# A change to a kernel

A Trainium2 kernel in Tile. Each change is traced through the code before it is run; then its result is given, and at the end why.

## The inputs

From the reference program:

~~~python
D_MODEL = 1024
BATCH = 1
SEQ = 512
DEPTH = 1
DEC_BATCH = 8
DEC_SEQ = 4
PAST_LEN = 512
PAGE_SIZE = 128
D_MIX = D_MODEL
H_ATT = 4
ATT_DQ = 64
ATT_KDIM = 2 * ATT_DQ
ATT_DV = D_MIX // 2 // H_ATT
H_ML = 4
ML_DH = D_MIX // 2 // H_ML
FFN_DIM = 2816
NUM_BUCKETS = 32
MAX_DISTANCE = 128
Q_BLOCK = 128
MLSTM_CHUNK = 64
EPS = 1e-6
D_IN = H_ATT * (2 * ATT_KDIM + ATT_DV) + 4 * H_ML * ML_DH + 2 * H_ML
kernel_name = 'hymba_diffattn_mlstm_macaron_step'
_drawn_inputs = setup_inputs
def setup_inputs(seed: int = 0) -> dict:
    key = jax.random.key(seed)
    ks = jax.random.split(key, 24)
    n_pages = PAST_LEN // PAGE_SIZE
    n_used = DEC_BATCH * n_pages
    n_phys = n_used + n_used // 4
    def nrm(k, shape, s):
        return jax.random.normal(k, shape, jnp.float32) * s
    x_prompt = nrm(ks[0], (BATCH, SEQ, D_MODEL), 1.0)
    x_sample = nrm(ks[1], (DEC_BATCH, DEC_SEQ, D_MODEL), 1.0)
    cache_k = nrm(ks[2], (DEPTH, n_phys, PAGE_SIZE, H_ATT, ATT_KDIM), 1.0)
    cache_v = nrm(ks[3], (DEPTH, n_phys, PAGE_SIZE, H_ATT, ATT_DV), 1.0)
    state_C = nrm(ks[4], (DEPTH, DEC_BATCH, H_ML, ML_DH, ML_DH), 0.1)
    state_n = nrm(ks[5], (DEPTH, DEC_BATCH, H_ML, ML_DH), 0.1)
    state_m = nrm(ks[6], (DEPTH, DEC_BATCH, H_ML), 1.0)
    page_table = jax.random.permutation(ks[7], n_phys)[:n_used].reshape(DEC_BATCH, n_pages).astype(jnp.int32)
    rel_bias = nrm(ks[8], (NUM_BUCKETS, H_ATT), 0.5)
    norm_gains = 1.0 + nrm(ks[9], (DEPTH, 6, D_MODEL), 0.05)
    ffn_w_gate = nrm(ks[10], (DEPTH, 2, D_MODEL, FFN_DIM), D_MODEL ** -0.5)
    ffn_w_up = nrm(ks[11], (DEPTH, 2, D_MODEL, FFN_DIM), D_MODEL ** -0.5)
    ffn_w_down = nrm(ks[12], (DEPTH, 2, FFN_DIM, D_MODEL), FFN_DIM ** -0.5)
    w_in = nrm(ks[13], (DEPTH, D_MODEL, D_IN), D_MODEL ** -0.5)
    b_i = nrm(ks[14], (DEPTH, 1, H_ML), 0.1)
    b_f = jnp.linspace(3.0, 6.0, H_ML, dtype=jnp.float32)[None, None, :] + nrm(ks[15], (DEPTH, 1, H_ML), 0.1)
    b_gates = jnp.concatenate([b_i, b_f], axis=1)
    lam_q = nrm(ks[16], (DEPTH, 2, ATT_DQ), 0.1)
    lam_k = nrm(ks[17], (DEPTH, 2, ATT_DQ), 0.1)
    attn_norm = 1.0 + nrm(ks[18], (DEPTH, ATT_DV), 0.05)
    mlstm_norm = 1.0 + nrm(ks[19], (DEPTH, ML_DH), 0.05)
    w_out = nrm(ks[20], (DEPTH, D_MIX, D_MODEL), D_MIX ** -0.5)
    return {'x_prompt': x_prompt, 'x_sample': x_sample, 'cache_k': cache_k, 'cache_v': cache_v,
            'state_C': state_C, 'state_n': state_n, 'state_m': state_m, 'page_table': page_table,
            'rel_bias': rel_bias, 'norm_gains': norm_gains, 'ffn_w_gate': ffn_w_gate, 'ffn_w_up': ffn_w_up,
            'ffn_w_down': ffn_w_down, 'w_in': w_in, 'b_gates': b_gates, 'lam_q': lam_q, 'lam_k': lam_k,
            'attn_norm': attn_norm, 'mlstm_norm': mlstm_norm, 'w_out': w_out}
def setup_inputs(seed=0):
    import zlib
    import numpy as np
    out = dict(_drawn_inputs(seed))
    spreads = {}
    factors = {'lam_q': 8.0, 'lam_k': 15.978, 'mlstm_norm': 2.971, 'attn_norm': 3.76}
    for name, (base, spread) in spreads.items():
        noise = np.random.default_rng([zlib.crc32(name.encode()), seed]).standard_normal(out[name].shape)
        drawn = base * np.exp(spread * noise) if base else spread * noise
        out[name] = __import__('jax').numpy.asarray(drawn.astype(out[name].dtype))
    for name, factor in factors.items():
        out[name] = (out[name] * factor).astype(out[name].dtype)
    return out
~~~

## The kernel

This version passes the check below. Parts that the changes do not touch are left out, as marked.

~~~python
import math
from contextlib import ExitStack
import numpy as np
import concourse.bass as bass
import concourse.tile as tile
from concourse import mybir
from concourse.bass import IndirectOffsetOnAxis
F32 = mybir.dt.float32
F32R = mybir.dt.float32r
I32 = mybir.dt.int32
AF = mybir.ActivationFunctionType
ALU = mybir.AluOpType
AX = mybir.AxisListType
PSUM = bass.MemoryType.PSUM
D = 1024
SEQ = 512
NB = 8
NT = 4
NS = NB * NT
T = SEQ + NS
HA = T // 2
HB = T - HA
BLOCKS = tuple(tuple((c + t, min(128, HA - t)) for t in range(0, HA, 128)) for c in (0, HA))
# ... lines 24 to 28 left out
DQ = 64
FFN = 2816
KT = D // 128
KF = FFN // 128
BAND = slice(128 - NS, 128)
WK = 4
PLAIN = 4
KEEP = 16
# ... lines 37 to 43 stand in the diff
WARM = 15
SETUP = ("t00 t01 t02 t03 t04 h00 h01 a00 h02 w00 a01 t05 h03 a02 t06 t07 m04 h04 w04 w10 d03 h05 h06 a05 m14 "
         "w14 h07 d04 a06 m04 a07 w20 w24 m14 m23 q0 q0 q0 q0 t10 t11 h10 d10 q0 m21 t12 h11 d11 q0 "
         "q1 m21 t13 h12 d12 q0 q1 m21 t14 h13 d13 q0 q1 m21 t15 h14 d14 q1 m21 t16 h15 d15 q1 t17 h16 d16 q1 "
         "h17 d17 q1 s01")
NQ = 2
AHEAD = 3
NBK = 32
# ... lines 52 to 62 left out
class _Pack:
    def __init__(self):
        self.cols = {}
        self.parts = []
        self.w = 0
    def add(self, name, a):
        a = np.asarray(a, np.float32)
        self.cols[name] = (self.w, a.shape[0], a.shape[1])
        self.parts.append((self.w, a))
# ... lines 72 to 118 left out
class _Side:
    def __init__(self):
        self.queues = {}
        self.active = {}
        self.width = {}
# ... lines 124 to 127 left out
    def add(self, name, gen):
        self.queues[name].append(gen)
    def step(self, *names):
        for name in names or self.queues:
            q, act = self.queues[name], self.active[name]
            while q and len(act) < self.width[name]:
                act.append(q.pop(0))
            for g in list(act):
                if next(g, StopIteration) is StopIteration:
                    act.remove(g)
# ... lines 138 to 143 left out
def _take(gen, n):
    for _ in range(n):
        next(gen)
def _run(*gens):
    while gens:
        gens = [g for g in gens if next(g, StopIteration) is not StopIteration]
class _Halves:
    def __init__(self, *tiles):
        self.tiles = tiles
    def __getitem__(self, key):
        p, k, *c = key
        if isinstance(k, slice):
            a, b = k.indices(KT)[:2]
            assert a // WK == (b - 1) // WK
            k, i = slice(a % WK, a % WK + b - a), a // WK
# ... lines 159 to 164 stand in the diff
        self.nc = tc.nc
        self.i = ins
        self.o = outs
        self.ctx = ctx
        self.cb, self.cm, self.cs = _constants()
    def cols(self, half):
        return slice(0, HA) if half == 0 else slice(HA, T)
    def hw(self, half):
        return HA if half == 0 else HB
    def load_raw(self, src, cols):
        nk = src.shape[1]
        t = self.raw.tile([128, 8, 256], F32, name="raw")
        self.nc.sync.dma_start(out=t[:, 0:nk, 0:cols], in_=src)
        return t
    def split(self, raw, nk, c0, pool=None, step=WK, into=None, r0=0):
        wh, wl = into or self.w_tiles(pool)
        w = []
        for k0 in range(0, nk, step):
            n = min(step, nk - k0)
            r = slice(r0 + k0, r0 + k0 + n)
            self.parts(raw[:, k0:k0 + n, c0:c0 + 128], wh[:, r], wl[:, r])
            w += [(wh[:, k, :], wl[:, k, :]) for k in range(r.start, r.stop)]
        return w
    def parts(self, src, high, low):
        self.nc.scalar.copy(out=high, in_=src)
        self.nc.vector.tensor_tensor(out=low, in0=src, in1=high.bitcast(F32), op=ALU.subtract)
    def w_tiles(self, pool=None):
        return [(pool or self.wt).tile([128, KT, 128], F32R, name=name) for name in ("wh", "wl")]
    def mm3(self, ps, w, xh, xl, k0, first, last):
        nc = self.nc
        for k, (wh, wl) in enumerate(w):
# ... lines 196 to 204 left out
    def acc_tile(self, half):
        return self.acc.tile([128, 512], F32, name="acc")[:, 0:self.hw(half)]
    def smp_tile(self, half):
        return self.smp.tile([128, 512], F32, name="smp")[:, 0:self.hw(half)]
    def ps_tile(self):
        return self.aux.tile([128, 512], F32, name="aux")
# ... lines 211 to 218 left out
        ps = self.ps_tile()
        self.nc.tensor.matmul(ps[:, 0:n], lhsT=self.ones, rhs=ss, start=True, stop=True)
        self.rstd_act(ps[:, 0:n], D, out)
    def h_tiles(self, half, ffn=False):
# ... lines 223 to 225 left out
    def h_high(self, half, k, gi, hh, xk=None):
        xk = self.X[:, k, self.cols(half)] if xk is None else xk
        self.nc.scalar.activation(out=hh[:, k, :], in_=xk, func=AF.Copy, scale=self.gain[:, gi * KT + k:gi * KT + k + 1])
    def h_low(self, half, k, gi, hh, hl, xk=None):
# ... lines 230 to 232 left out
    def h_sums(self, hs, half, adder=None):
# ... lines 234 to 236 left out
        for k in range(KT):
            if k == 0:
                sq = ss
            elif adder and half:
                sq = self.tmp.tile([128, HA], F32, name="sqe", bufs=4)[:, 0:n]
            else:
                sq = self.tmp.tile([128, HA], F32, name="sq", bufs=3)[:, 0:n]
            nc.scalar.activation(out=sq, in_=self.X[:, k, self.cols(half)], func=AF.Square)
            if k:
                eng = adder if adder and (half == 0 or k < 5) else nc.vector
# ... lines 247 to 261 left out
    def post_evac(self, ps, m, half, gi, first, add=False, minus=False):
# ... lines 263 to 269 left out
        sq = ss if first else self.tmp.tile([128, HA], F32, name="sqe", bufs=4)[:, 0:self.hw(half)]
# ... lines 271 to 299 left out
    def ffn_views(self, li):
        return [self.i[n][0, li].rearrange("(k p) m -> p k m", p=128)
                for n in ("ffn_w_gate", "ffn_w_up", "ffn_w_down")]
    def ffn_first(self, li, between=None, lead=None):
        raws = lead or [self.raw.tile([128, 8, 256], F32, name="raw") for _ in range(2)]
        for sub in range(2):
            cs = slice(sub * 128, sub * 128 + 128)
            n = WK if sub == 0 and between else KT
            for k0 in range(0, KT, n):
                for t, w in zip(raws, self.ffn_views(li)):
                    if lead is not None and sub == k0 == 0 and t is raws[0]:
                        continue
                    self.nc.sync.dma_start(out=t[:, k0:k0 + n, cs], in_=w[:, k0:k0 + n, cs])
                    if between and sub and t is raws[0]:
                        between()
        return raws
    def ffn_weights(self, li, first=None, skip=0):
        wg, wu, _ = self.ffn_views(li)
        for mc in range(PLAIN // 2):
            cs = slice(mc * 256, mc * 256 + 256)
            if mc == 0:
                rg, ru = first or self.ffn_first(li)
            else:
                rg = self.load_raw(wg[:, :, cs], 256)
                ru = self.h8.tile([128, 8, 256], F32, name="h8")
                self.nc.sync.dma_start(out=ru, in_=wu[:, :, cs])
            for sub in range(2):
                for r in (rg, ru):
                    if skip:
                        skip -= 1
# ... lines 330 to 355 stand in the diff
        def less(out, x, y):
            nc.vector.tensor_tensor(out=out, in0=x, in1=y, op=ALU.subtract)
        def neither(out, x, y):
            nc.vector.scalar_tensor_tensor(out=out, in0=x, scalar=-1.0, in1=y, op0=ALU.mult, op1=ALU.subtract)
        for p in order:
            for i, (n11, n12, n21, n22) in enumerate(ns):
                if p == 5:
                    less(n11, n11, n12)
                elif p == 6:
                    neither(n11, n22, n11)
                elif p == 7:
                    less(n12, n22, n12)
                elif p == 4:
                    neither(n21, n21, n11)
                pool, name = places[p][i]
                x = pool.tile([128, 2, WK, HALF], F32R, name=name)
                t[p].append(x)
                self.parts({1: n11, 5: n11, 6: n11, 2: n21, 7: n12, 3: n22, 4: n21}[p], x[:, 0], x[:, 1])
                yield
    def seven(self, ps, p, w, cs=slice(0, 128), first=False, last=False):
        nc = self.nc
        wh, wl = w
        n = WK * len(self.t[p])
        for k in range(n):
            high, low = (self.t[p][k // WK][:, a, k % WK, :] for a in range(2))
            st = first and k == 0
            sp = last and k == n - 1
            nc.tensor.matmul(ps, lhsT=wh[:, k, cs], rhs=high, start=st, stop=False, skip_group_check=True)
# ... lines 384 to 448 stand in the diff
        gen, ready = ws
        def weight():
            return ready.pop(0) if ready else next(gen)
        with ExitStack() as ctx:
# ... lines 453 to 459 stand in the diff
                nc.vector.tensor_tensor(out=sg, in0=pg, in1=self.rs(hs, half), op=ALU.mult)
                if early:
                    t = self.tmp.tile([128, HA], F32, name="sqe", bufs=4)[:, 0:n]
                    nc.scalar.activation(out=t, in_=sg, func=AF.Exp, scale=-1.0)
                    nc.scalar.activation(out=t, in_=t, func=AF.Ln, bias=1.0)
                    nc.scalar.activation(out=t, in_=t, func=AF.Exp, scale=-1.0)
                    nc.vector.tensor_tensor(out=sg, in0=sg, in1=t, op=ALU.mult)
                else:
                    nc.scalar.activation(out=sg, in_=sg, func=AF.Silu)
                sgs[m, half] = sg
            def upper_out(pu, m, half):
                sg = sgs.pop((m, half))
                uu = self.tmp.tile([128, HA], F32, name="sqe", bufs=4)[:, 0:self.hw(half)]
                nc.vector.tensor_tensor(out=uu, in0=pu, in1=self.rs(hs, half), op=ALU.mult)
                nc.vector.tensor_tensor(out=uu, in0=uu, in1=sg, op=ALU.mult)
                nc.gpsimd.dma_start(out=spill[:, m, self.cols(half)], in_=uu)
# ... lines 476 to 490 left out
            if not lead:
                first = [self.mmh(p, x, hs, 0) for p, x in zip((pg, pu, pn), w)]
                _run(first[0])
                next(before)
                for g in first[1:]:
                    _run(g)
                self.rs(hs, 0)
            ps = [self.acc_tile(1), self.acc_tile(1), self.ps_tile()[:, 0:HB]]
            second = [self.mmh(p, x, hs, 1) for p, x in zip(ps, w)]
            for k in range(WK):
                if k == 1 and not lead:
                    lead_out()
                for g in second:
                    next(g)
# ... lines 505 to 512 left out
            pn = self.ps_tile()[:, 0:HA]
            self.rs(hs, 1)
            _run(self.mmh(pn, w, hs, 0))
            gate_out(ps[0], 0, 1)
            upper_out(ps[1], 0, 1)
            gate_out(ps[2], 1, 1)
            upper_out(pn, 1, 0)
            upper(1, 1, w)
            if lead:
                _run(lead)
            xd = tc.dram_tile([128, KT, T], F32, name="x_ffn%d" % li)
# ... lines 524 to 585 stand in the diff
        places = {1: (t, t), 5: (h8, h8), 6: (t, h8), 2: (h8, t), 7: (t, t), 4: (h8, h8), 3: (t, t)}
        halves = [slice(0, HALF), slice(HALF, T)]
        quarters = [tuple(ns[2 * a + i][:, :, c] for a in range(2) for c in halves) for i in range(2)]
        making = self.factors(places, quarters, (1, 5, 6, 2, 7, 4, 3))
        def rows_of(a, j, up, n=KH):
            c = 512 * up + 256 * j
            return wd[:, a * KH:a * KH + n, c:c + 256]
        def raw(a, up, n=KH, pool=None):
            ts = []
            for j in range(2):
                x = pool(j) if pool else self.raw.tile([128, 8, 256], F32, name="raw")
                nc.sync.dma_start(out=x[:, 0:n], in_=rows_of(a, j, up, n))
                ts.append(x)
            return ts
        def more(ts, j, a, up):
            nc.gpsimd.dma_start(out=ts[j], in_=rows_of(a, j, up), accum_op=ALU.add)
        def parted(ts, i, n=KH):
            w = self.w_tiles()
            self.parts(ts[i // 2][:, 0:n, i % 2 * 128:i % 2 * 128 + 128], *(x[:, 0:n] for x in w))
            return w
        def plain(ps, w, half, k0, n, first, last):
            sl = halves[half]
            wh, wl = w
            for k in range(k0, k0 + n):
                h, low = (x[:, sl] for x in rows[KEEP + k])
                nc.tensor.matmul(ps, lhsT=wh[:, k, :], rhs=h, start=first and k == k0, stop=False, skip_group_check=True)
                nc.tensor.matmul(ps, lhsT=wh[:, k, :], rhs=low, start=False, stop=False, skip_group_check=True)
                self.last_mm = nc.tensor.matmul(ps, lhsT=wl[:, k, :], rhs=h, start=False,
                                                stop=last and k == k0 + n - 1, skip_group_check=True).ins
        u = raw(2, 1, OWN)
        g0 = raw(0, 0, KH, lambda j: self.x_tile(j, (128, KH, 256)))
        sums = raw(0, 1, KH, lambda j: late.tile([128, KH, 256], F32, name="late%d" % li))
        for j in range(2):
            more(sums, j, 1, 1)
        lead = [(i, 1, [0, 1]) for i in range(4)] + [(i, 0, [0]) for i in range(4)]
        held = []
# ... lines 622 to 628 stand in the diff
                u = raw(2, 0, OWN)
# ... lines 630 to 636 stand in the diff
            if i < 2 and up:
                _take(making, 2)
        close()
        g1 = raw(1, 0)
        a = []
        left = {5: sums, 1: g0, 6: sums, 2: g1, 7: g0}
        for p in DOWN:
            if p == 7:
                u1 = raw(1, 1)
                left[4] = u1
            for i in range(4):
                w = parted(left[p], i)
                if p == 1:
                    a.append(self.acc_tile(0) if i < 3 else self.smp_tile(0))
                ps = self.ps_tile()[:, 0:HALF] if p in (5, 2) else a[i]
                if i % 2 and p in (5, 6):
                    more(sums, i // 2, p - 5, 0)
                if i % 2 and p == 6:
                    more(g0, i // 2, 0, 1)
                self.seven(ps, p, w, first=p in (5, 1, 2), last=p in (5, 2, 4))
                m0, m1 = y[0][:, i, :], y[1][:, i, :]
                if p == 5:
                    nc.scalar.copy(out=m1, in_=ps)
                    x = y[1][:, 4 + i, :]
                    nc.vector.tensor_tensor(out=x, in0=ps, in1=x, op=ALU.add)
                elif p == 1:
                    nc.vector.tensor_tensor(out=m0, in0=ps, in1=m0, op=ALU.add)
                elif p == 6:
# ... lines 665 to 678 left out
        u = raw(2, 0, OWN, None if li else lambda j: self.ha.tile([128, OWN, 256], F32, name="ha"))
# ... lines 680 to 688 left out
    def next_h(self, gi, weights, take):
        hs = [None, None]
        ws = (weights, [])
        def steps():
# ... lines 693 to 704 left out
    def memory(self):
        nc, tc, ec = self.nc, self.tc, self.ctx.enter_context
        self.per = ec(tc.tile_pool(name="per", bufs=1))
        self.h8 = ec(tc.tile_pool(name="h8", bufs=4))
        self.raw = ec(tc.tile_pool(name="raw", bufs=2))
        self.wt = ec(tc.tile_pool(name="wt", bufs=3))
        self.tmp = ec(tc.tile_pool(name="tmp", bufs=2))
        self.rp = ec(tc.tile_pool(name="rp", bufs=1))
        self.acc = ec(tc.tile_pool(name="accp", bufs=3, space=PSUM))
        self.aux = ec(tc.tile_pool(name="auxp", bufs=3, space=PSUM))
        self.smp = ec(tc.tile_pool(name="smpp", bufs=2, space=PSUM))
        per = self.per
        self.xp = ec(tc.tile_pool(name="xp", bufs=1))
        self.X = _Halves(self.x_tile(0), self.x_tile(1))
        self.base = per.tile([128, self.cb.w], F32, name="base")
        self.ident = self.base[:, 0:128]
        self.gain = per.tile([128, 48], F32, name="gain")
        self.minus = per.tile([128, 48], F32, name="minus")
# ... lines 723 to 726 left out
    def x_tile(self, i, shape=(128, WK, T), dtype=F32):
        return self.xp.tile(list(shape), dtype, name="X%d" % i)
    def setup(self):
# ... lines 730 to 733 left out
        xp = self.i["x_prompt"][0]
# ... lines 735 to 741 left out
        raws = [self.raw.tile([128, 8, 256], F32, name="raw") for _ in range(2)]
# ... lines 743 to 754 left out
        first = self.ffn_first(0, second, raws)
        gp = self.smp.tile([128, 512], F32, name="smp")
        for _ in range(WARM):
# ... lines 758 to 761 left out
        for gi in (1, 5):
# ... lines 763 to 774 left out
        def parts(half, k):
            hh, hl = hs[half][:2]
            self.h_high(half, k, 0, hh, xps[half, k])
            self.h_low(half, k, 0, hh, hl, xps[half, k])
        def copy(half, k, f):
            f(out=self.X[:, k, self.cols(half)], in_=xps.pop((half, k)))
# ... lines 781 to 784 left out
        ps = self.acc_tile(0), self.smp_tile(0), self.smp_tile(0)
        products = [self.mmh(*a, hs, 0) for a in zip(ps, w)]
        parted = {}
        def split(a, k0):
            if a not in parted:
                parted[a] = self.w_tiles()
            w[a].extend(self.split(first[a % 2][:, k0:], WK, a // 2 * 128, into=parted[a], r0=k0))
        def step(a, n):
            _take(products[a], n)
        jobs = {"t": turn, "h": parts, "w": split, "m": step, "s": sums, "q": lambda a: next(squares[a]),
# ... lines 795 to 811 left out
        ps = self.ps_tile()
# ... lines 813 to 819 left out
    def mix_consts(self, mp, gk):
# ... lines 821 to 844 left out
        rows = gk.tile([128, 2], I32, name="rows")
        nc.vector.tensor_copy(out=rows, in_=scv("rows"))
# ... lines 847 to 860 left out
        ps = self.ps_tile()
# ... lines 862 to 882 left out
    def gate_weights(self):
        nc = self.nc
        win = self.i["w_in"][0].rearrange("(k p) m -> p k m", p=128)
        raw = self.rp.tile([128, 8, 8], F32, name="raw_gates")
        nc.sync.dma_start(out=raw, in_=win[:, :, 28 * 128:28 * 128 + 8])
        w = []
        wh = self.wt.tile([128, KT, 128], F32R, name="wh")
        for k0 in range(0, KT, WK):
# ... lines 891 to 901 left out
        for k, (high, both) in enumerate(w):
# ... lines 903 to 910 left out
    def gates(self, mp, gk, ig, lf):
# ... lines 912 to 972 left out
        for _ in range(6):
            yield
        ps = self.ps_tile()
# ... lines 976 to 991 left out
        rows = ex[:, 2].rearrange("a h t -> a (h t)")
# ... lines 993 to 998 left out
        ps = self.ps_tile()
# ... lines 1000 to 1011 left out
        nc.scalar.copy(out=self.ds, in_=ds)
# ... lines 1013 to 1018 left out
        ps = self.ps_tile()
# ... lines 1020 to 1026 left out
        ps = self.acc_tile(half)
# ... lines 1028 to 1037 left out
        for half in range(2):
# ... lines 1039 to 1042 left out
        ps = self.ps_tile()
        for b in range(4):
            nc.tensor.transpose(ps[:, b * 128:b * 128 + 128], src[:, b * 128:b * 128 + 128], self.ident)
        nc.scalar.copy(out=dst, in_=ps.rearrange("p (b d) -> p b d", b=4))
    def head_out(self, y, rows, which):
        nc = self.nc
        ps = self.ps_tile()
# ... lines 1050 to 1074 left out
    def key_parts(self, k):
        nc = self.nc
        self.ks = [self.pg.tile([128, 528], F32R, name="cs", bufs=2)[:, 0:SEQ] for _ in range(2)]
        for c, kc in enumerate(self.ks):
            own, other = self.comp(c)
            nc.scalar.copy(out=kc[own], in_=k[own, 0:SEQ])
            nc.vector.tensor_tensor(out=kc[other], in0=k[own, 0:SEQ], in1=kc[own].bitcast(F32), op=ALU.subtract)
    def query_parts(self, q):
        nc = self.nc
        self.qt = qt = self.pg.tile([128, 4, 128], F32R, name="vb", bufs=1)
        for c in range(2):
            own, other = self.comp(c)
# ... lines 1087 to 1128 left out
        ps = self.ps_tile()
# ... lines 1130 to 1132 left out
        nc.scalar.copy(out=aT[:, 0:n], in_=ps[:, 0:n])
# ... lines 1134 to 1156 left out
        ahead = [page(0, 4 * g + j, pg) for g, pg, j in todo[:AHEAD]]
        dm = self.mcv("dmask")
        for g in range(2):
            lg = self.smp.tile([128, 512], F32, name="smp")
# ... lines 1161 to 1173 left out
                        ps = self.smp.tile([128, 512], F32, name="smp")
# ... lines 1175 to 1188 left out
                    ps = self.smp.tile([128, 512], F32, name="smp")
# ... lines 1190 to 1197 left out
            ln = self.smp.tile([128, 512], F32, name="smp")
# ... lines 1199 to 1216 left out
            s2 = self.pg.tile([128, 128], F32, name="s2", bufs=1)
            nc.vector.tensor_scalar(out=s2, in0=self.mcv("sel2"), scalar1=z[:, 2:3], scalar2=None, op0=ALU.mult)
            yield
            ps = self.smp.tile([128, 512], F32, name="smp")
# ... lines 1221 to 1225 left out
            ps2 = self.smp.tile([128, 512], F32, name="smp")
# ... lines 1227 to 1231 left out
            po = self.smp.tile([128, 512], F32, name="smp")
# ... lines 1233 to 1255 left out
            ps = self.smp.tile([128, 512], F32, name="smp")
# ... lines 1257 to 1294 left out
        ps = self.ps_tile()
# ... lines 1296 to 1304 left out
        last = None
# ... lines 1306 to 1352 left out
        ahead = [next(self.states), next(self.states)]
        ps = self.ps_tile()
        sm = self.sm.rearrange("p a h t -> p (a h t)")
        last = [sm[:, a * 128 + 32 * h - 96:a * 128 + 32 * h + 32] for a in (1, 2)]
# ... lines 1357 to 1380 left out
        ns = self.ps_tile()
# ... lines 1382 to 1404 left out
        ps = self.ps_tile()
# ... lines 1406 to 1415 left out
        ps = self.ps_tile()
# ... lines 1417 to 1428 left out
        ps = self.acc_tile(half)
# ... lines 1430 to 1444 left out
    def mix(self, hs, ws, gpost, finish, before):
# ... lines 1446 to 1449 left out
        xd = tc.dram_tile([128, KT, T], F32, name="x_keep")
# ... lines 1451 to 1460 left out
        with ExitStack() as ctx:
# ... lines 1462 to 1489 left out
                    low = self.tmp.tile([128, HA], F32, name="sqe", bufs=4)[0:36, 0:self.hw(half)]
# ... lines 1491 to 1517 left out
            self.pg = ec(tc.tile_pool(name="pg", bufs=2))
# ... lines 1519 to 1572 left out
            def gated(c0, c1):
                for h in range(H):
                    y = self.X[:, H + h, c0:c1]
                    nc.vector.tensor_tensor(out=y, in0=y, in1=og[h][:, c0:c1], op=ALU.mult)
# ... lines 1577 to 1615 left out
        self.ha = self.ctx.enter_context(tc.tile_pool(name="ha1", bufs=4))
        with tc.tile_pool(name="wt2", bufs=KT - KEPT) as pool:
# ... lines 1618 to 1632 left out
        xt = [self.ha.tile([128, 2, D], F32, name="ha") for _ in range(3)]
        few = HA - 256
        spots = (BLOCKS[0], ((HA, few), (HA + few, 128), (HA + few + 128, 128)))
        blocks = [[(t0, n, xt[2][0:n, half, :] if n < 128 else xt[half][:, (t0 - half * HA) // 128, :])
                   for t0, n in spots[half]] for half in range(2)]
        def plain(t0, n, x, kk):
            ps = self.ps_tile()
            for k in range(4):
                nc.tensor.transpose(ps[0:n, k * 128:k * 128 + 128], self.X[:, kk * 4 + k, t0:t0 + n], self.ident)
            nc.scalar.copy(out=x[0:n, kk * 512:kk * 512 + 512], in_=ps[0:n, :])
# ... lines 1643 to 1649 left out
                ps = self.smp.tile([128, 512], F32, name="smp")
            elif i == 2 and kk == last // 4:
                ps = self.acc.tile([128, 512], F32, name="acc")
# ... lines 1653 to 1676 left out
        small = self.ha.tile([128, 2, D], F32, name="ha")[:, 0, :]
# ... lines 1678 to 1692 left out
        sums = self.acc.tile([128, 512], F32, name="acc")[:, 0:3]
        for i, (t0, n, _) in enumerate(blocks[1]):
# ... lines 1695 to 1697 left out
        last = 3
# ... lines 1699 to 1714 left out
            self.ha = ctx.enter_context(self.tc.tile_pool(name="ha0", bufs=4))
# ... lines 1716 to 1720 left out
        rest = self.mix(hs2, ws2, 3, fin4, fin)
# ... lines 1722 to 1732 left out
def kernel(**inputs):
# ... lines 1734 to 1736 left out
    arrays, ins, outs = {}, {}, {}
# ... lines 1738 to 1742 left out
        ins[name] = nc.dram_tensor(f"in_{name}_dram", a.shape, mybir.dt.from_np(a.dtype), kind="ExternalInput").ap()
    for i, (name, shape) in enumerate(_OUTS):
        outs[name] = nc.dram_tensor(f"out_{i}_dram", shape, F32, kind="ExternalOutput").ap()
# ... lines 1746 to 1750 left out
~~~

## The check

Each version is built for the chip and then run in the instruction-level simulator with its race detector on. The run must end, and the outputs must be finite and agree with the reference within bounds. A version can fail by a data race, a semaphore race, a deadlock, NaN or inf, wrong values, a read of memory that it has not written, or a refusal by the build. The simulator fills memory that was never written with NaN and refuses most reads of bytes that still belong to an earlier tile. Tile gives a tile its slot at its first write; tiles of one tag take their slots in the order in which the code first writes them, while other ready work may be reordered; a deadlock over slots is found when the kernel is built.

## Change 1, to the kernel above

~~~diff
--- before.py
+++ after.py
@@ -37,7 +37,18 @@
 OWN = KF - KEEP
 KH = KEEP // 2
 HALF = T // 2
-PRODUCTS = (1, 5, 6, 2, 7, 3, 4)
+ROWS = 3
+ORDER = (11, 5, 4, 2, 1, 16, 7, 9, 8, 19, 0, 12, 17, 18, 6, 10, 13, 3, 14, 15)
+CHAINS = ((11, 4), (5, 7, 9), (2, 16, 0), (1, 8), (19, 12, 17), (18,), (6, 13, 14), (10, 3, 15))
+RIGHT = {11: ("00", 1, "21"), 5: ("00",), 4: ("00", 1, "31"), 2: ("21",), 1: ("20", -1, "21"), 16: ("10", 1, "21"),
+         7: ("10", 1, "20"), 9: ("00", 1, "30"), 8: ("30", -1, "31"), 19: ("10",), 0: ("10", 1, "31"),
+         12: ("00", 1, "20"), 17: ("10", 1, "30"), 18: ("31",), 6: ("01", -1, "00"), 10: ("11", -1, "10"),
+         13: ("11", 1, "21"), 3: ("11", 1, "31"), 14: ("01", 1, "31"), 15: ("01", 1, "21")}
+LEFT = {11: "s3", 5: "s0", 4: "s1", 2: "s5", 1: "22", 16: "s2", 7: "12", 9: "13", 8: "23", 19: "s2", 0: "s4", 12: "02",
+        17: "03", 18: "s1", 6: "20", 10: "21", 13: "11", 3: "01", 14: "10", 15: "00"}
+SUMS = {11: ("02=02-22", "s3=00-02"), 5: ("s0=10-13", "s0=s0-s3"), 4: ("10=10-20", "s1=13-10"),
+        2: ("s2=11-12", "s5=s2+s3"), 16: ("s2=s2+22",), 7: ("12=12-22",), 19: ("s4=01-03", "s2=s4-s2"),
+        0: ("s4=21-s4",), 18: ("s1=s1+s4", "s1=23-s1"), 3: ("01=01-21",)}
 DOWN = (5, 1, 6, 2, 7, 4)
 A_STEPS = 5
 KEPT = 3
@@ -159,6 +170,11 @@
         else:
             k, i = k % WK, k // WK
         return self.tiles[i][(p, k, *c)]
+class _Pair:
+    def __init__(self, *tiles):
+        self.tiles = tiles
+    def one(self, a):
+        return self.tiles[a] if len(self.tiles) == 2 else self.tiles[0][:, a * HALF:a * HALF + HALF]
 class _Builder:
     def __init__(self, tc, ins, outs, ctx):
         self.tc = tc
@@ -330,26 +346,42 @@
                     else:
                         yield self.split(r, KT, sub * 128, step=KT)
     def u_tiles(self, li, ctx):
-        return ctx.enter_context(self.tc.tile_pool(name="u%d" % li, bufs=1))
-    def right_parts(self, gi, place, pool):
-        nc = self.nc
-        n = place[:, 0:KT]
-        def scaled(k0):
-            for k in range(k0, k0 + WK):
-                nc.vector.scalar_tensor_tensor(out=n[:, k, :], in0=self.X[:, k, :],
-                                               scalar=self.minus[:, gi * KT + k:gi * KT + k + 1], in1=self.r,
+        return ctx.enter_context(self.tc.tile_pool(name="u%d" % li, bufs=3))
+    def right_parts(self, gi, own, factors):
+        nc = self.nc
+        n = [own.tile([128, WK, T], F32, name="u") for _ in range(2)]
+        def scaled(i):
+            for k in (2 * i, 2 * i + 1):
+                nc.vector.scalar_tensor_tensor(out=n[k // WK][:, k % WK, :], in0=self.X[:, k, :],
+                                               scalar=self.gain[:, gi * KT + k:gi * KT + k + 1], in1=self.r,
                                                op0=ALU.mult, op1=ALU.mult)
-        scaled(0)
-        yield
-        h8 = self.h8, "h8"
-        places = {p: [(pool, "t")] if p in (1, 5, 6) else [h8] for p in PRODUCTS}
-        quarters = [tuple(n[:, k:k + WK, c:c + HALF] for k in (0, WK) for c in (0, HALF))]
-        making = self.factors(places, quarters, PRODUCTS)
-        for _ in range(2):
-            next(making)
-            yield
-        scaled(WK)
-        yield from making
+        def block(name):
+            i, j = (int(c) for c in name)
+            return n[i // 2][:, i % 2 * 2:i % 2 * 2 + 2, j * HALF:j * HALF + HALF]
+        homes = [(factors, "t")] * 3 + [(self.h8, "h8")] * 3 + [(self.xp, "X0"), (self.xp, "X1"), (self.h8, "h8"), (own, "u")]
+        self.t = {}
+        for i in (0, 2, 3, 1):
+            scaled(i)
+            yield
+        for i, p in enumerate(ORDER):
+            if i % 2 == 0:
+                pool, name = homes[i // 2]
+                two = pool.tile([128, 2, 2, 2, HALF], F32R, name=name)
+            high, low = (two[:, i % 2, a] for a in range(2))
+            self.t[p] = high, low
+            x, *more = RIGHT[p]
+            x = block(x)
+            if p == 2:
+                nc.scalar.activation(out=high, in_=x, func=AF.Copy, scale=-1.0)
+                nc.vector.scalar_tensor_tensor(out=low, in0=x, scalar=-1.0, in1=high.bitcast(F32), op0=ALU.mult,
+                                               op1=ALU.subtract)
+            else:
+                if more:
+                    sign, y = more
+                    nc.gpsimd.tensor_tensor(out=low.bitcast(F32), in0=x, in1=block(y), op=ALU.add if sign > 0 else ALU.subtract)
+                    x = low.bitcast(F32)
+                self.parts(x, high, low)
+            yield
     def factors(self, places, ns, order):
         nc = self.nc
         self.t = t = {p: [] for p in order}
@@ -384,65 +416,88 @@
             nc.tensor.matmul(ps, lhsT=wh[:, k, cs], rhs=low, start=False, stop=False, skip_group_check=True)
             self.last_mm = nc.tensor.matmul(ps, lhsT=wl[:, k, cs], rhs=high, start=False, stop=sp,
                                             skip_group_check=True).ins
-    def quadrants(self, loaded, raws, small, kept, put, beside, making):
-        nc = self.nc
-        flat = self.X.tiles[0].rearrange("p k t -> p (k t)")
-        s3 = flat[:, 0:1024].rearrange("p (k m) -> p k m", k=WK)
-        space = flat[:, 1024:1024 + 2 * T].rearrange("p (a t) -> p a t", a=2)
-        C0, C1 = slice(0, HALF), slice(HALF, T)
-        def plus(out, x, y):
-            nc.vector.tensor_tensor(out=out, in0=x, in1=y, op=ALU.add)
-        for u in range(PLAIN, KF, 2):
-            (g0, g1), (u0, u1) = ((r[:, 0:WK], r[:, WK:KT]) for r in loaded)
-            if PLAIN < u < KF - 2:
-                loaded = raws(u + 2)
-            uu = kept(u) if u < KEEP else space
-            p1, p5, u2 = (small.tile([128, 2, HALF], F32, name=name) for name in ("p1", "p5", "u2"))
-            a, b = [], []
-            for p in PRODUCTS:
-                if u == PLAIN:
+    def left_sum(self, text, views):
+        out, (x, op, y) = text.split("=")[0], (text[-5:-3], text[-3], text[-2:])
+        x, y, out = views[x], views[y], views[out]
+        self.nc.gpsimd.tensor_tensor(out=out, in0=x, in1=y, op=ALU.add if op == "+" else ALU.subtract)
+    def triples(self, homes, scratch, places, load, put, making):
+        nc = self.nc
+        chain = {p: i for i, c in enumerate(CHAINS) for p in c}
+        banks = [("acc", "acc"), ("aux", "aux"), ("smp", "smp"), ("acc", "aux")]
+        def bank(name):
+            return {"acc": self.acc, "aux": self.aux, "smp": self.smp}[name].tile([128, 512], F32, name=name)[:, 0:HALF]
+        def both(out, x, y, eng=nc.vector):
+            whole = all(len(z.tiles) == 1 for z in (out, x, y))
+            for o, a, b in [[z.tiles[0] for z in (out, x, y)]] if whole else [[z.one(i) for z in (out, x, y)] for i in range(2)]:
+                eng.tensor_tensor(out=o, in0=a, in1=b, op=ALU.add)
+        count = (KF - PLAIN) // ROWS
+        load(0)
+        for i in range(count):
+            u = PLAIN + i * ROWS
+            if i + 1 < count:
+                load(i + 1)
+            views = {"%d%d" % (m, k): homes[i % 2][k][:, :, :, m * 128:m * 128 + 128] for m in range(ROWS) for k in range(4)}
+            views.update(("s%d" % j, scratch[j].rearrange("p (k a m) -> p k a m", k=2, a=2)) for j in range(6))
+            at = places(i)
+            live = {}
+            def gated(m, half, y):
+                g, x = y.one(0), y.one(1)
+                nc.scalar.activation(out=g, in_=g, func=AF.Silu)
+                put(u + m, half, g, x)
+            for s, p in enumerate(ORDER):
+                if i == 0:
                     next(making, None)
-                    if p == 5:
-                        loaded = raws(u + 2)
-                if p == 5:
-                    plus(s3, g0, u0)
-                    plus(u0, u0, u1)
-                elif p == 6:
-                    plus(u0, u0, g0)
-                elif p == 3:
-                    plus(u0, u0, g1)
-                src = {1: g0, 2: g1, 4: u1, 7: s3}.get(p, u0)
-                w = [x.rearrange("p (k a) m -> p k (a m)", a=2) for x in self.w_tiles()]
-                self.parts(src, *w)
-                for r in range(2):
-                    if p == 1:
-                        a.append(self.acc.tile([128, 512], F32, name="acc")[:, 0:HALF])
-                    elif p == 5:
-                        b.append(self.ps_tile()[:, 0:HALF])
-                    ps = b[r] if p in (5, 3) else self.smp.tile([128, 512], F32, name="smp")[:, 0:HALF] if p == 2 else a[r]
-                    self.seven(ps, p, w, slice(r * 128, r * 128 + 128), p in (1, 5, 2), p in (2, 3, 4))
-                    if p in (1, 5, 6):
-                        nc.scalar.copy(out={1: p1, 5: p5, 6: u2}[p][:, r], in_=ps)
-                    elif p == 2:
-                        x = uu[:, r, C0]
-                        plus(x, ps, p1[:, r])
-                        nc.scalar.activation(out=x, in_=x, func=AF.Silu, scale=-1.0)
-                    elif p == 7:
-                        plus(uu[:, r, C1], ps, p5[:, r])
-                    elif p == 3:
-                        x = u2[:, r]
-                        plus(x, ps, x)
-                        nc.scalar.activation(out=x, in_=x, func=AF.Silu, scale=-1.0)
-                    elif p == 4:
-                        x = uu[:, r, C0]
-                        nc.vector.tensor_tensor(out=x, in0=ps, in1=x, op=ALU.mult)
-                    if u == PLAIN:
-                        next(beside, None)
-                if p == 3:
-                    x = uu[:, :, C1]
-                    nc.vector.tensor_tensor(out=x, in0=x, in1=u2, op=ALU.mult)
-            if u >= KEEP:
-                put(u, uu)
+                for text in SUMS.get(p, ()):
+                    self.left_sum(text, views)
+                if s % 2 == 0:
+                    wh, wl = (x.rearrange("p (b k a m) -> p b k a m", b=2, k=2, a=2) for x in
+                              (y.rearrange("p k m -> p (k m)") for y in self.w_tiles()))
+                self.parts(views[LEFT[p]], wh[:, s % 2], wl[:, s % 2])
+                c = chain[p]
+                first, last = p == CHAINS[c][0], p == CHAINS[c][-1]
+                if first:
+                    live[c] = [bank(name) for name in banks[c % 4]]
+                high, low = self.t[p]
+                for a in range(2):
+                    ps = live[c][a]
+                    for k in range(2):
+                        nc.tensor.matmul(ps, lhsT=wh[:, s % 2, k, a, :], rhs=high[:, k, :], start=first and k == 0, stop=False,
+                                         skip_group_check=True)
+                        nc.tensor.matmul(ps, lhsT=wh[:, s % 2, k, a, :], rhs=low[:, k, :], start=False, stop=False,
+                                         skip_group_check=True)
+                        self.last_mm = nc.tensor.matmul(ps, lhsT=wl[:, s % 2, k, a, :], rhs=high[:, k, :], start=False,
+                                                        stop=last and k == 1, skip_group_check=True).ins
+                    name = {11: "8", 5: "10", 2: "11", 1: "1", 16: "9", 8: "20", 19: "01", 6: "21", 10: "x"}.get(p)
+                    if name:
+                        nc.scalar.copy(out=at[name].one(a), in_=ps)
+                    to = {4: ("10", "10"), 9: ("y", "8"), 0: ("01", "01"), 17: ("8", "8"), 18: ("6", "6"), 14: ("11", "11"),
+                          15: ("01", "01")}.get(p)
+                    if to:
+                        nc.vector.tensor_tensor(out=at[to[0]].one(a), in0=ps, in1=at[to[1]].one(a), op=ALU.add)
+                if p == 1:
+                    both(at["8"], at["8"], at["1"], nc.gpsimd)
+                    both(at["11"], at["11"], at["10"], nc.gpsimd)
+                elif p == 16:
+                    both(at["8"], at["8"], at["9"])
+                elif p == 9:
+                    gated(1, 0, at["y"])
+                elif p == 0:
+                    both(at["6"], at["01"], at["10"], nc.gpsimd)
+                elif p == 17:
+                    gated(0, 0, at["8"])
+                elif p == 18:
+                    both(at["20"], at["20"], at["6"])
+                    gated(2, 0, at["20"])
+                elif p == 10:
+                    both(at["21"], at["21"], at["x"], nc.gpsimd)
+                    both(at["21"], at["21"], at["6"])
+                    gated(2, 1, at["21"])
+                elif p == 14:
+                    gated(1, 1, at["11"])
+                elif p == 15:
+                    gated(0, 1, at["01"])
+                put(None, s)
+            put(None, None)
     def ffn(self, li, hs, ws, gpre, gpost, finish, before=None, u=None, lead=None, done=None):
         nc, tc = self.nc, self.tc
         wd = self.ffn_views(li)[2]
@@ -453,7 +508,7 @@
             own = u if u is not None else self.u_tiles(li, ctx)
             rows = {}
             sgs = {}
-            spill = tc.dram_tile([128, PLAIN, T], F32, name="u_keep%d" % li)
+            spill = tc.dram_tile([128, KEEP, T], F32, name="u_keep%d" % li)
             def gate_out(pg, m, half, early=False):
                 n = self.hw(half)
                 sg = self.tmp.tile([128, HA], F32, name="sq", bufs=3)[:, 0:n]
@@ -524,62 +579,103 @@
             for k in range(0, KT, WK):
                 nc.gpsimd.dma_start(out=xd[:, k:k + WK], in_=self.X[:, k:k + WK])
             factors = ctx.enter_context(tc.tile_pool(name="t%d" % li, bufs=3))
-            place = own.tile([128, 2 * OWN, T], F32, name="u")
-            making = self.right_parts(gpre, place, factors)
+            making = self.right_parts(gpre, own, factors)
             more = tc.tile_pool(name="more%d" % li, bufs=1)
             small = more.__enter__()
             views = self.ffn_views(li)
-            def raws(m):
-                if m == PLAIN:
-                    g = place[:, KT:2 * OWN].rearrange("p k t -> p (k t)")[:, 0:2048].rearrange("p (k m) -> p k m", k=KT)
-                else:
-                    g = self.raw.tile([128, 8, 256], F32, name="raw")
-                u = self.X.tiles[1].rearrange("p k t -> p (k t)")[:, 0:2048].rearrange("p (k m) -> p k m", k=KT)
-                if (m - PLAIN) % 4 == 0:
-                    u = small.tile([128, 8, 256], F32, name="rawx")
-                for r, w in zip((g, u), views):
-                    nc.sync.dma_start(out=r, in_=w[:, :, m * 128:m * 128 + 256])
-                return g, u
-            steps = 3
+            pieces = []
+            def quarter(flat):
+                return flat[:, 0:6 * 256].rearrange("p (k a m) -> p k a m", k=2, a=2)
+            def generic(pool, n, **kw):
+                pieces.append(pool.tile([128, *n], F32, **kw).rearrange("p a b -> p (a b)"))
+                return pieces[-1]
+            homes = [{}, {}]
+            scratch = []
+            def load(i):
+                if i < 2:
+                    for k in (2, 0, 3, 1):
+                        flat = (generic(small, (8, 256), name="rawx%d" % k) if k in (2, 0) else generic(self.raw, (8, 256), name="raw")) \
+                            if i == 0 else generic(self.ha, (WK, T), name="ha")
+                        homes[i][k] = quarter(flat)
+                        scratch.append(flat[:, 6 * 256:6 * 256 + 512])
+                for k in (2, 0, 3, 1):
+                    for a in range(2):
+                        c = (PLAIN + i * ROWS) * 128
+                        nc.sync.dma_start(out=homes[i % 2][k][:, :, a, :], in_=views[a][:, 2 * k:2 * k + 2, c:c + ROWS * 128])
+            def places(i):
+                if not spots:
+                    for _ in range(2):
+                        x = generic(own, (WK, T), name="u")
+                        spots.extend(x[:, j * T:j * T + T] for j in range(4))
+                names = ("8", "10", "11", "1", "9", "20", "01", "6", "y")
+                rest = iter(spots)
+                at = {}
+                for name in names:
+                    if name in ("8", "10"):
+                        flat = pieces[4 + 2 + (name == "10")][:, 6 * 256:6 * 256 + T]
+                    elif i == 0 and name in ("11", "1", "9"):
+                        t = "sq" if name == "11" else "sqe"
+                        at[name] = _Pair(*(self.tmp.tile([128, HA], F32, name=t, bufs=3 if t == "sq" else 4) for _ in range(2)))
+                        continue
+                    else:
+                        flat = next(rest)
+                    at[name] = _Pair(flat)
+                at["x"], at["21"] = at["1"], at["9"]
+                return at
+            spots = []
             jobs = [(f, m, half) for m in range(2, PLAIN) for half in range(2) for f in (gate, upper)]
-            ahead, last = 2, len(jobs) - 3
-            done, w = 0, None
-            for i, (f, m, half) in enumerate(jobs[:last]):
+            w = None
+            for i, (f, m, half) in enumerate(jobs):
                 if i % 4 == 0:
                     w = {gate: weight(), upper: weight()}
-                if i == 0:
-                    first = raws(PLAIN)
                 f(m, half, w[f])
-                upto = max(0, steps * (i + 1 - ahead) // (last - ahead))
-                for _ in range(done, upto):
-                    next(making)
-                done = upto
-            def beside():
-                for f, m, half in jobs[last:]:
-                    f(m, half, w[f])
-                    yield
-            ns = []
-            def kept(m):
-                if not ns:
-                    ns.extend(self.ha.tile([128, WK, T], F32, name="ha") for _ in range(KEEP // WK))
-                elif m == PLAIN + 2:
-                    nc.gpsimd.dma_start(out=ns[0], in_=spill)
-                return ns[m // WK][:, m % WK:m % WK + 2, :]
-            def put(m, uu):
-                i = 2 * (m - KEEP)
-                if i == 0:
-                    self.own = own.tile([128, 2 * OWN, T], F32R, name="u")
-                s = self.own[:, i:i + 4].rearrange("p (a b) t -> p a b t", a=2)
-                self.parts(uu, s[:, 0], s[:, 1])
-                rows.update({m + a: (s[:, 0, a, :], s[:, 1, a, :]) for a in range(2)})
-            self.quadrants(first, raws, small, kept, put, beside(), making)
+                if i:
+                    _take(making, 2)
+            self.own = []
+            held = []
+            def put_own(m, half, x):
+                if (m - KEEP) % 2 == 0 and half == 0 and len(self.own) <= (m - KEEP) // 2:
+                    pass
+                s = self.own[(m - KEEP) // 2][:, :, (m - KEEP) % 2, self.cols(half)]
+                self.parts(x, s[:, 0], s[:, 1])
+            def put(m, half, g=None, x=None):
+                if m is None:
+                    if half is None or not held and len(self.own) == 3:
+                        return
+                    if held_from and half in (2, 4, 6) and len(self.own) < 3:
+                        self.own.append(factors.tile([128, 2, 2, T], F32R, name="t"))
+                        k = len(self.own) - 1
+                        for a in range(2):
+                            rows[KEEP + 2 * k + a] = self.own[k][:, 0, a, :], self.own[k][:, 1, a, :]
+                        for item in [h for h in held if (h[0] - KEEP) // 2 == k]:
+                            held.remove(item)
+                            put_own(*item)
+                    return
+                if m < KEEP:
+                    nc.vector.tensor_tensor(out=x, in0=x, in1=g, op=ALU.mult)
+                    nc.sync.dma_start(out=spill[:, m, self.cols(half)], in_=x)
+                elif m < KEEP + ROWS:
+                    n = len(held)
+                    z = self.tmp.tile([128, HA], F32, name="sqe", bufs=4) if n < 4 else self.tmp.tile([128, HA], F32, name="sq", bufs=3)
+                    nc.vector.tensor_tensor(out=z, in0=x, in1=g, op=ALU.mult)
+                    held.append((m, half, z))
+                    if n == 2 * ROWS - 1:
+                        held_from.append(True)
+                else:
+                    nc.vector.tensor_tensor(out=x, in0=x, in1=g, op=ALU.mult)
+                    put_own(m, half, x)
+            held_from = []
+            self.triples(homes, scratch, places, load, put, making)
             more.__exit__(None, None, None)
-            self.down(li, ns, rows, factors, ctx.enter_context(tc.tile_pool(name="late%d" % li, bufs=2)), xd, gpost,
+            ns = [self.ha.tile([128, WK, T], F32, name="ha") for _ in range(KEEP // WK)]
+            for i, x in enumerate(ns):
+                nc.gpsimd.dma_start(out=x, in_=spill[:, WK * i:WK * i + WK])
+            self.down(li, ns, rows, own, ctx.enter_context(tc.tile_pool(name="late%d" % li, bufs=2)), xd, gpost,
                       finish)
     def down(self, li, ns, rows, factors, late, xd, gpost, finish):
         nc, tc = self.nc, self.tc
         wd = self.ffn_views(li)[2]
-        t, h8 = (factors, "t"), (self.h8, "h8")
+        t, h8 = (factors, "u"), (self.h8, "h8")
         self.table()
         self.post_tiles(self.h8, "h8")
         y = self.yt
@@ -622,7 +718,7 @@
         def close():
             i, up, hs, w, ps = held.pop(0)
             for half, p in zip(hs, ps):
-                plain(p, w, half, OWN - 2, 2, False, True)
+                plain(p, w, half, OWN - ROWS, ROWS, False, True)
                 nc.scalar.activation(out=y[half][:, 4 * up + i, :], in_=p, func=AF.Copy, scale=-1.0 if up else 1.0)
         for i, up, hs in lead:
             if i == 0 and not up:
@@ -630,7 +726,7 @@
             w = parted(u, i, OWN)
             ps = [self.ps_tile()[:, 0:HALF] if (i + half) % 2 else self.acc_tile(0) for half in hs]
             for half, p in zip(hs, ps):
-                plain(p, w, half, 0, OWN - 2, True, False)
+                plain(p, w, half, 0, OWN - ROWS, True, False)
             held.append((i, up, hs, w, ps))
             if len(held) > 1:
                 close()
~~~

### Trace

1. The hunks in order.
- Constants: `PRODUCTS` gives way to `ROWS = 3`, `ORDER` (20 products), `CHAINS`, `RIGHT`, `LEFT`, `SUMS`.
- `_Pair`: a view of two halves of width `HALF` = 272.
- `u_tiles`: the pool goes from `bufs=1` to `bufs=3`. `right_parts`: two tiles `n` of tag "u", and ten factor tiles `two` in tags "t", "h8", "X0", "X1", "u"; new GpSimd sums.
- `quadrants` becomes `left_sum` and `triples`: PSUM tags acc, aux, smp; weight tags wh, wl.
- `spill` grows to `KEEP` = 16 rows.
- `ffn`: `load` (rawx2, rawx0, raw, ha), `places` ("u", sq, sqe, spare columns of ha), `put` ("t", sq, sqe, `spill`), `ns` reloaded from `spill`.
- `down`: receives `own` and uses tag "u"; `plain` splits at `OWN - ROWS`.

2. Counts. T = 544, KF = 22, OWN = 6. `count = (22 - 4) // 3` = 6, so u = 4, 7, 10, 13, 16, 19 and the last row is 21. The last `load` reads columns 2432 to 2816, equal to FFN. `plain` covers k = 0..2 and then 3..5, six rows in all.

3. Shapes. `quarter` takes 1536 = 2·2·384 elements. `scratch` takes 1536:2048 of tiles with 2048 or 2176 elements. `load(0)` and `load(1)` both run before `places(0)`, so `pieces[6]` and `pieces[7]` exist. They are ha tiles of 2176 elements, and 1536 + 544 = 2080 fits. Each `two` is 2·2·2·272·4 = 8704 bytes, the same as an X tile, 4·544·4.

4. Space. Tag "u" held 12·544·4 = 26112 bytes and now holds 3·8704 = 26112. Tag "t" stays at 3·8704. Pool `more` goes from 8192 + 3·2176 = 14720 to 16384, which is 1664 bytes more. The full total needs pools whose lines are left out.

5. Progress of `making`. `jobs` has 2·2·2 = 8 entries, and `if i: _take(making, 2)` gives 14 steps. Four go to `scaled`, ten to ORDER positions 0 to 9. In trip i = 0 of `triples`, `next(making, None)` at step s makes position 10 + s:
- s = 0 makes position 10;
- s = 8 makes position 18 (p = 14);
- s = 9 makes position 19 (p = 15).
Every factor is traced before the step that multiplies it, so `self.t[p]` is always defined.

6. PSUM chains by step: c0 acc, acc (s 0–2); c1 aux, aux (1–7); c2 smp, smp (3–10); c3 acc, aux (4–8); c4 acc, acc (9–12); c5 aux, aux (13); c6 smp, smp (14–18); c7 acc, aux (15–19). The peaks are acc 2 of 3, aux 3 of 3 (s 4–7) and smp 2 of 2. Each chain owns its tiles and sets `start=first and k == 0` once. The copies in mid-chain are synchronised reads of a partial sum, which the Trainium skill, "PSUM — Partial Sum Buffer", allows. No slot is short here.

7. Tag "u", three slots. Does the fourth tile find a slot? First writes in code order:
- `n[0]` by `scaled(0)` and `n[1]` by `scaled(2)`: slots one and two.
- `places(0)` makes two tiles, `x = generic(own, (WK, T), name="u")`, here called A and B. For i = 0 the names "8" and "10" go to ha columns, and "11", "1", "9" go to tmp tiles. So "20", "01", "6", "y" take `spots[0..3]`, all in A.
- ORDER gives s = 7 for p = 9. There `to` is `("y", "8")`, and `nc.vector.tensor_tensor(out=at[to[0]].one(a), ...)` writes A. That takes slot three.
- At s = 8, `making` reaches position 18, where `homes[9]` is `(own, "u")`. The first write of this `two` is `nc.gpsimd.tensor_tensor(out=low.bitcast(F32), in0=x, in1=block(y), ...)` with `RIGHT[14] = ("01", 1, "31")`.

8. Which slot can be released for that write? `block("01")` is in `n[0 // 2]` = `n[0]` and `block("31")` is in `n[3 // 2]` = `n[1]`. The instruction that needs the slot reads both tiles, so neither is released before it runs. Position 19, `("01", 1, "21")`, reads both again into the same `two`.

A is released only after its last access. In trip 0, p = 15 at s = 19 adds its PSUM chain into `at["01"]`, which is `spots[1]` in A, and those matmuls read `self.t[15]`, inside the waiting `two`. In trips 1 to 5, A holds "11", and p = 14 adds into it from matmuls on `self.t[14]`.

Can reordering give `two` the third slot first? Tiles of one tag are first written in code order, and A's write at s = 7 comes before the write of `two` at s = 8. The cycle is closed: `two` waits for a slot, `n[0]` and `n[1]` wait for the writes into `two`, and A waits for matmuls that read `two`. It holds on every schedule. The caller that passes `u` is left out; the only printed maker of this pool is `u_tiles` with `bufs=3`.

9. Tag "t", three slots, holds positions 0–5 through all trips. `held` fills in trip 4 (m = 16, 17, 18): four sqe tiles in 4 slots and two sq tiles in 3. `held_from` is set at s = 19. In trip 5, `self.own` grows after s = 2, 4 and 6, while the old tiles are last read at s = 1, 3 and 5. The first `put_own` for m = 20 comes at s = 7 and finds `self.own[2]`. This handover has room.

10. Tags h8, X0, X1. Four factor tiles fill the 4 h8 slots. The printed earlier user `ru` is finished by the `weight()` calls at job 4. X0 and X1 are taken at positions 12 and 14, after `scaled` and the copy to `xd` have read X. The lines that place `hs` are left out.

11. Reads before writes. At p = 11, "02=02-22" reads loaded weights, and s3 is written before `LEFT[11]` reads it. s0, s1, s2, s5 and s4 are each first written in `SUMS` of 5, 4, 2, 2 and 19 before use. "6" is written at p = 0 (s = 10) and read at s = 13. Rows 0–3 of `spill` come from `upper_out` and rows 4–15 from `put`, both halves, before `ns` loads them.

12. Operands. The `nc.gpsimd` calls of `both` and `left_sum` touch SBUF only; PSUM is read by `nc.scalar` and `nc.vector`, with one PSUM input each. GpSimd writes an F32 view of the F32R tile `low` before `parts` rewrites it. Whether the build accepts that, the Trainium skill does not say, so this stays open.

13. Weighing. The slot cycle on tag "u" in steps 7 and 8 follows from printed lines and is certain. The 1664 extra bytes and the F32 view of `low` are only possible refusals. The algebra of the 20 products is not verified, but it could matter only in a run, which comes after the build. The forecast is a deadlock over the "u" slots, found when the kernel is built.

Verdict before the run: it deadlocks (chance of passing: 4 in 100).

### Result

The version deadlocked.

~~~text
DeadlockException: Deadlock detected!
Tile raw_3371 (needed by I-3372, InstDMACopy from kernel.py::693) is waiting for a slot of tag 'raw' (without tag= or offset=, a tile's tag is its name) of pool 'raw' (bufs=2); all of that tag's slots are held by raw_898, raw_899.
Tile X0_3375 (needed by I-3376, InstDMACopy from kernel.py::693) is waiting for a slot of tag 'X0' (without tag= or offset=, a tile's tag is its name) of pool 'xp' (bufs=1); all of that tag's slots are held by X0_977.
Tile X1_3377 (needed by I-3378, InstDMACopy from kernel.py::693) is waiting for a slot of tag 'X1' (without tag= or offset=, a tile's tag is its name) of pool 'xp' (bufs=1); all of that tag's slots are held by X1_1023.
Tile ha_3355 (needed by I-3359, InstDMACopy from kernel.py::672) is waiting for a slot of tag 'ha' (without tag= or offset=, a tile's tag is its name) of pool 'ha0' (bufs=4); all of that tag's slots are held by ha_908, ha_909, ha_910, ha_911.
Tile u_1116 (needed by I-1117, InstTensorTensor from kernel.py::381) is waiting for a slot of tag 'u' (without tag= or offset=, a tile's tag is its name) of pool 'u0' (bufs=3); all of that tag's slots are held by u_675, u_676, u_920.
Tile wh_1487 (needed by I-1489, InstTensorCopy from kernel.py::205) is waiting for a slot of tag 'wh' (without tag= or offset=, a tile's tag is its name) of pool 'wt' (bufs=3); all of that tag's slots are held by wh_1316, wh_1408, wh_1446.
Tile smp_1430 (needed by I-1432, InstMatmult from kernel.py::464) is waiting for a slot of tag 'smp' (without tag= or offset=, a tile's tag is its name) of pool 'smpp' (bufs=2); all of that tag's slots are held by smp_1244, smp_1245.
Tile aux_1451 (needed by I-1459, InstMatmult from kernel.py::464) is waiting for a slot of tag 'aux' (without tag= or offset=, a tile's tag is its name) of pool 'auxp' (bufs=3); all of that tag's slots are held by aux_1263, aux_1390, aux_1391.
[cut]
~~~

## Trying a fix

Steps 7 and 8 found it: u_1116 is `two` of positions 18 and 19; u_675 and u_676 are likely `n[0]` and `n[1]`, u_920 A. Both positions must be traced before s = 7 writes A. The message is cut; drawing `making` faster costs no slot.

~~~diff
--- before.py
+++ after.py
@@ -447,5 +447,6 @@
             for s, p in enumerate(ORDER):
                 if i == 0:
-                    next(making, None)
+                    for _ in range(2):
+                        next(making, None)
                 for text in SUMS.get(p, ()):
                     self.left_sum(text, views)
~~~

Two draws per step make positions 10 to 19 by s = 4, so `two` takes the third "u" slot. Then `n[0]` and `n[1]` have had their last readers and serve A at s = 7 and B in trip 1. The tags X0, X1 and h8 are wanted a few steps earlier, with the same counts. The algebra of all six outputs checks by hand. The larger `more` pool remains the chief risk, since its total rests on left-out lines. Chance of passing: 66 in 100.

The patched version was refused by the build.

~~~text
DOES NOT COMPILE: [INTERNAL_ERROR] [NCC_INLA001] Unhandled exception with message: === BIR verification failed ===
Reason: Instruction output is consumed by FP32r matmult I-943 but is not rounded to FP32r
Instruction: I-743
Opcode: TensorTensor
Instruction Source: (TensorTensor: I-743)Source Kernel "kernel:"File "kernel.py",line 381
Output index: 0
Argument AP:
Access Pattern: [[2176,128],[1,544]]
Offset: 544
Memory Location: {t_742}@SB<0,185440>(128x8704)#Internal DebugInfo: <t_742||[128, 2, 2, 2, 272]>
[cut]
~~~

### A second try, on top of the first

The first fault is gone: the message names no slot. The one it hid is the point step 12 left open. I-743, a TensorTensor, writes `t_742` at offset 544 over 544 elements. In `two`, of shape [128, 2, 2, 2, 272], that is `two[:, 0, 1]`, the `low` of position 0, p = 11. The line `out=low.bitcast(F32)` stores an unrounded sum there, and the FP32r matmult I-943 reads that tile. `parts` rewrites `low` first, yet the build objects to this writer. The other fifteen products with a sum share the line. The sum needs full F32 storage: rounding it on output would lose bits that `low` must carry. Two "sqe" tiles of `HA` = 272 columns hold one sum and are free again after `parts`.

~~~diff
--- before.py
+++ after.py
@@ -379,7 +379,11 @@
                 if more:
                     sign, y = more
-                    nc.gpsimd.tensor_tensor(out=low.bitcast(F32), in0=x, in1=block(y), op=ALU.add if sign > 0 else ALU.subtract)
-                    x = low.bitcast(F32)
-                self.parts(x, high, low)
+                    y = block(y)
+                    for k in range(2):
+                        z = self.tmp.tile([128, HA], F32, name="sqe", bufs=4)[:, 0:HALF]
+                        nc.gpsimd.tensor_tensor(out=z, in0=x[:, k, :], in1=y[:, k, :], op=ALU.add if sign > 0 else ALU.subtract)
+                        self.parts(z, high[:, k, :], low[:, k, :])
+                else:
+                    self.parts(x, high, low)
             yield
     def factors(self, places, ns, order):
~~~

Every write into `two` now has an F32R output, so the refusal should go. No bytes are added. The sums end at s = 4, before p = 1 first writes "1" and s = 5 first writes "9", which then keep all four "sqe" slots. The `two` of position 18 still precedes A. A fault in the run, such as a race or a bound on the values, may still be hidden, but the build has placed `t_742`, which eases the doubt about space. Chance of passing: 77 in 100.

The patched version passed the check.

The run confirms the pair of edits: the slot cycle and the refusal are gone; the patched version was not run on a chip. The patch cures the deadlock. It gives up one-position-per-step making in trip 0 and in-place sums. Try 1's "Both positions must be traced before s = 7 writes A" overstates: position 18's first write has to precede A's to get slot three, while position 19 reads `n[0]` and `n[1]` without needing A. Keeping "20", "01", "6" and "y" of trip 0 in another tag with room for them is another way, which was not tried. The second edit computes the same factors as before: `parts` already rewrote `low` before any matmult read it, so the edit only moves the unrounded sum to a tile that the build accepts.

## Why change 1 failed

The check's rule decides the first fault: a slot comes at a tile's first write, in code order within a tag. The earlier kernel wrote `place` and then `self.own`, one after the other, in one slot. For the second, the build demands a rounded FP32r output from a writer like this TensorTensor whose tile an FP32r matmult consumes, even if rewritten. Earlier, `factors` summed in F32 tiles, and `parts` alone wrote the factors.

On a chip. The build stops while the instructions are being ordered, so no program exists and nothing reaches a chip.

The trace in hindsight. Steps 7 and 8 decided the first run, and they hold. The pool size in step 8 rested on a left-out caller; the message confirms `bufs=3`. Step 10 rested on left-out lines for `hs`. The space doubt of step 4 stopped no build. Step 12's open point became the second refusal, which step 13 had weighed as only possible; the patched version no longer writes the F32 view of `low`. Step 13 left the algebra unverified; the patched version's outputs agree with the reference within the check's bounds.

To carry over. When a change puts more tiles into one pool tag, list their first writes in code order against `bufs`. For each tile beyond the slot count, check that some holder's last access depends neither on that tile nor on a later one of the tag. Keep unrounded F32 sums out of tiles that FP32r matmuls read.
